# A change to a kernel

A Trainium2 kernel in raw Bass. Each change is traced through the code before it is run; then its result is given, and at the end why.

## The inputs

From the reference program:

~~~python
D_MODEL = 2048
BATCH = 1
SEQ = 256
DEPTH = 2
DEC_BATCH = 1
DEC_SEQ = 64
PAST_LEN = 128
CHUNK = 64
N_META = 16
ROPE_THETA = 10000.0
EPS = 1e-6
Q_BLOCK = 128
N_AB = (DEPTH + 1) // 2
N_CD = DEPTH // 2
A_HEADS = 8
A_KV_HEADS = 2
A_HEAD_DIM = D_MODEL // 2 // A_HEADS
IDX_HEADS = 16
IDX_DIM = 64
TOPK_MAX = 256
B_HEADS = 8
B_Q_RANK = D_MODEL // 4
B_KV_RANK = D_MODEL // 8
B_NOPE = 128
B_ROPE = 64
B_V = D_MODEL // 2 // B_HEADS
C_WIDTH = D_MODEL // 2
C_BLOCKS = 8
C_BLOCK = C_WIDTH // C_BLOCKS
CONV_W = 4
RG_C = 8.0
D_HEADS = 4
D_KDIM = D_MODEL // 2 // D_HEADS
D_VDIM = 256
D_FF = 4 * D_MODEL
AB_SPLITS = [A_HEADS * A_HEAD_DIM, A_KV_HEADS * A_HEAD_DIM, A_KV_HEADS * A_HEAD_DIM,
             IDX_HEADS * IDX_DIM, IDX_DIM, IDX_HEADS, B_Q_RANK, B_KV_RANK, B_ROPE]
AB_IN = sum(AB_SPLITS)
AB_OUT = A_HEADS * A_HEAD_DIM + B_HEADS * B_V
CD_SPLITS = [C_WIDTH, C_WIDTH, D_HEADS * D_KDIM, D_HEADS * D_KDIM, D_HEADS * D_VDIM, D_HEADS * D_VDIM]
~~~

The reference program's inputs, by name, type and shape:

~~~text
x_prompt: float32 [1, 256, 2048]
x_sample: float32 [1, 64, 2048]
cache_a_k: float32 [1, 1, 128, 2, 128]
cache_a_v: float32 [1, 1, 128, 2, 128]
cache_a_kidx: float32 [1, 1, 128, 64]
cache_b_latent: float32 [1, 1, 128, 256]
cache_b_krope: float32 [1, 1, 128, 64]
state_c_conv: float32 [1, 1, 3, 1024]
state_c_h: float32 [1, 1, 1024]
state_d_s: float32 [1, 1, 4, 256, 256]
meta_tokens: float32 [16, 2048]
norm_mix: float32 [2, 2048]
norm_mlp: float32 [2, 2048]
ab_w_in: float32 [1, 2048, 3472]
ab_w_out: float32 [1, 2048, 2048]
a_q_norm: float32 [1, 128]
a_k_norm: float32 [1, 128]
b_q_lat_norm: float32 [1, 512]
b_w_uq: float32 [1, 512, 1536]
b_kv_lat_norm: float32 [1, 256]
b_w_ukv: float32 [1, 256, 2048]
b_qn_norm: float32 [1, 128]
b_qr_norm: float32 [1, 64]
b_kn_norm: float32 [1, 128]
b_kr_norm: float32 [1, 64]
cd_w_in: float32 [1, 2048, 6144]
cd_w_out: float32 [1, 2048, 2048]
c_conv_w: float32 [1, 4, 1024]
c_conv_b: float32 [1, 1024]
c_gate_a_w: float32 [1, 8, 128, 128]
c_gate_a_b: float32 [1, 1024]
c_gate_x_w: float32 [1, 8, 128, 128]
c_gate_x_b: float32 [1, 1024]
c_lambda: float32 [1, 1024]
d_out_norm: float32 [1, 256]
mlp_w_up: float32 [2, 2048, 8192]
mlp_w_down: float32 [2, 8192, 2048]
~~~

## The kernel

This version passes the check below. Parts that the changes do not touch are left out, as marked.

~~~python
from contextlib import ExitStack
import numpy as np
import concourse.bass as bass
from concourse import mybir
F32 = mybir.dt.float32
F32R = mybir.dt.float32r
ACT = mybir.ActivationFunctionType
ALU = mybir.AluOpType
P = 128
D = 2048
KT = D // P
NS_TOK, NMETA, SEQ = 64, 16, 256
TP = NMETA + SEQ
T = NS_TOK + TP
PAST = 128
KEYS = PAST + T
CHUNK = 64
EPS = 1e-6
UNIT = 1024
CU = 8
NR = 4
U_ABIN, N_ABIN = 0, 7
U_UQ = U_ABIN + CU * N_ABIN
U_KN = U_UQ + 6
U_V = U_KN + 2
U_ABOUT = U_V + 2
U_MLP0 = U_ABOUT + 4 * CU
U_CDIN, N_CDIN = U_MLP0 + 32 * CU, 12
GATE_CHUNKS, GATE_AT = (2, 3, 4, 5), 7
U_CDOUT = U_CDIN + N_CDIN * CU + len(GATE_CHUNKS)
U_MLP1 = U_CDOUT + 4 * CU
N_UNITS = U_MLP1 + 32 * CU
G_ABIN = 0
G_ABOUT = G_ABIN + N_ABIN
G_MLP0 = G_ABOUT + 4
G_CDIN = G_MLP0 + 32
G_CDOUT = G_CDIN + N_CDIN
G_MLP1 = G_CDOUT + 4
G_END = G_MLP1 + 32
KA, KK, WI, QI, CKV, VA, CQ, QA = 0, 2, 3, 4, 12, 14, 16, 20
CX, CG, DK, DQ, DV, DG = 0, 8, 16, 24, 32, 40
# ... lines 42 to 44 left out
SEG = [0, 208, 416, 752]
# ... lines 46 to 58 left out
NGAIN = _n
# ... lines 60 to 66 left out
        self.eng, self.sem, self.n = eng, sem, 0
# ... lines 68 to 73 left out
    def link(self, ins):
        self.need(self.mark(ins))
def build(nc, x_in, wstream, gains_in, cst_in, tabs_in, adm_in, ret_in, decq_in,
# ... lines 77 to 79 left out
    with ctx:
        def sem(name):
            return ctx.enter_context(nc.semaphore(name))
# ... lines 83 to 89 left out
        def place(name, shape, offset, dt=F32):
            size = int(np.prod(shape[1:])) * 4
            assert offset % 32 == 0 and offset + size <= end, (name, offset, size, end)
            return nc.alloc_sbuf_tensor_at(name, shape, dt, offset=offset)
        TB = T * 4
        x = keep("x", [P, KT, T])
        stage = keep("stage", [P, NR, UNIT])
# ... lines 97 to 101 left out
        rstd = keep("rstd", [P, T])
        gains = keep("gains", [P, NGAIN])
# ... lines 104 to 112 left out
        ident, swap, ones, pairs = (cst[:, i, :] for i in range(4))
        decq = place("decq", [P, 4, NS_TOK], tab_at + 2 * TB)
        A = cur[0]
        xh = place("xh", [P, KT, T], A, F32R)
        xl = place("xl", [P, KT, T], A + KT * TB, F32R)
        moh = place("moh", [P, KT, T], A, F32R)
        mol = place("mol", [P, KT, T], A + KT * TB, F32R)
        qlath = place("qlath", [P, 4, T], A, F32R)
        qlatl = place("qlatl", [P, 4, T], A + KT * TB, F32R)
        lath = place("lath", [P, 2, KEYS], A + 8 * TB, F32R)
        latl = place("latl", [P, 2, KEYS], A + 8 * TB + 2 * KEYS * 4, F32R)
# ... lines 124 to 127 left out
        B = A + 2 * KT * TB
# ... lines 129 to 156 left out
        hh = place("hh", [P, 16, T], B, F32R)
        hl = place("hl", [P, 16, T], B + 16 * TB, F32R)
        mt1 = place("mt1", [P, 4, T], B + 32 * TB)
        mt2 = place("mt2", [P, 4, T], B + 36 * TB)
# ... lines 161 to 166 stand in the diff
        G1 = (C1 + 2 * (T + 6) * 4 + 31) // 32 * 32
        xc = place("xc", [P, 2, T], G1)
        xch = place("xch", [P, 2, T], G1 + 2 * TB, F32R)
        xcl = place("xcl", [P, 2, T], G1 + 4 * TB, F32R)
        rg = place("rg", [P, 2, T], G1 + 6 * TB)
        ig = place("ig", [P, 2, T], G1 + 8 * TB)
# ... lines 173 to 185 left out
        PS = ctx.enter_context(nc.psum_tensor("PS", [P, 8, 512], F32))
        def gcol(name, i=0, rows=slice(0, P)):
            c = GAIN[name] + i
            return gains[rows, c:c + 1]
        stage_full = [sem(f"stage_full{i}") for i in range(NR)]
        hi_ready = sem("hi_ready")
        lo_ready = sem("lo_ready")
# ... lines 193 to 199 stand in the diff
        ssq_ready, ssum_done, rms_ready = sem("ssq_ready"), sem("ssum_done"), sem("rms_ready")
        dchain, achain, pchain = sem("dchain"), sem("achain"), sem("pchain")
        hh_ready, hl_ready, hsq_done = sem("hh_ready"), sem("hl_ready"), sem("hsq_done")
# ... lines 203 to 243 left out
        doh_ready, dol_ready = sem("doh_ready"), sem("dol_ready")
        block = ctx.enter_context(nc.Block())
        zt4 = zt[:].rearrange("p (c m) t -> p c m t", m=4)
        cosb = tab[:, 0, :].unsqueeze(1).to_broadcast([P, 2, T])
        sinb = tab[:, 1, :].unsqueeze(1).to_broadcast([P, 2, T])
        def halves(k):
            t0 = (DK, DQ)[k // 2] + 4 * (k % 2)
            v = z2[:, t0:t0 + 4, :].rearrange("p (h e) t -> p h e t", e=2)
# ... lines 252 to 264 stand in the diff
                    sp.dma_start(stage[:, s, :], wstream[i * NR + s]).then_inc(stage_full[s], 16)
            for u in range(N_UNITS // NR * NR, N_UNITS):
                sp.wait_ge(lo_ready, u - NR + 1)
                sp.dma_start(stage[:, u % NR, :], wstream[u]).then_inc(stage_full[u % NR], 16)
        @block.scalar
        def _(act):
            ch = Chain(act, achain)
            def split(u, i=None, per=0):
                s = u % NR
                act.wait_ge(stage_full[s], at(i, 16 * per // NR, 16 * (u // NR + 1)))
# ... lines 275 to 298 stand in the diff
                for s in range(8 + 3):
                    if s < 8:
# ... lines 301 to 307 left out
                    if 2 <= s < 10:
# ... lines 309 to 312 left out
                        act.activation(pta[:, g % 2], PS[:, 4, :].rearrange("p (a b) -> p a b", a=4),
                                       ACT.Copy).then_inc(pta_ready, 1)
                    if s >= 3:
                        g = g0 + s - 3
# ... lines 317 to 323 stand in the diff
                        g = 16 * L + c
# ... lines 325 to 350 stand in the diff
            act.dma_start(kA[:, :, 0:PAST], past_k).then_inc(past_in, 16)
# ... lines 352 to 360 stand in the diff
            act.activation(spt[:, 1, :], spt[:, 0, :], ACT.Exp, scale=-1.0).then_inc(sp_exp, 1)
            def ab_piece(g, j):
                if g == 1:
                    if j == 4:
                        act.wait_ge(evac, 1)
                        act.activation(sq4[:, 0:3], zt[:, 0:3, :], ACT.Square).then_inc(k_sq, 1)
# ... lines 367 to 370 left out
                    if j == 8:
                        act.wait_ge(k_psum, 1)
                        act.activation(wiT[:].rearrange("p a b -> p (a b)"), PS[:, 0, 0:48],
                                       ACT.Copy).then_inc(tok_copied, 1)
                for n, (gc, k) in enumerate(IDX_AT):
                    if (g, j) == (gc, k + 4):
                        for h in (2 * n, 2 * n + 1):
# ... lines 378 to 382 left out
                            act.activation(rt[:, h % 2, 416:752], PS[:, b + 1, 0:336], ACT.Relu,
                                           scale=1.0 / 32).then_inc(relu_ready, 1)
# ... lines 385 to 435 left out
            for c in range(2):
# ... lines 437 to 440 left out
                act.activation(k4, PS[:, 0:4, 0:KEYS], ACT.Copy).then_inc(kn_raw, 1)
                split(U_KN + 4 + c)
                act.wait_ge(kn_raw, c + 1)
                act.activation(sqk[:, c], k4, ACT.Square).then_inc(kn_sq, 1)
            for c in range(2):
                act.wait_ge(unit_done, U_V + c + 1)
                dst = vB[:, :, 512 * c:512 * c + 512]
                act.activation(dst[0:80, 1, :], PS[0:80, 1, :], ACT.Copy)
                act.activation(dst[:, 0, :], PS[:, 0, :], ACT.Copy)
                act.activation(dst[:, 2:4, :], PS[:, 2:4, :], ACT.Copy).then_inc(qkv_evac, 1)
                split(U_V + 4 + c)
                if c == 0:
                    act.wait_ge(kn_ms, 1)
                    act.activation(sdk[0:8], PS[0:8, 4, 0:KEYS], ACT.Sqrt, bias=gcol("eps", rows=slice(0, 8))
# ... lines 455 to 468 stand in the diff
                    if j == 4:
                        act.wait_ge(evac, G_CDIN + 1 + g // 2)
# ... lines 471 to 475 left out
                        src = z2[:, CX + 2 * g:CX + 2 * g + 2, :]
                        act.activation(cxp[:, :, 0:3], cstate[:, 2 * g:2 * g + 2, :], ACT.Copy)
                        act.activation(cxp[:, :, 3:3 + NS_TOK], src[:, :, 0:NS_TOK], ACT.Copy)
                        act.activation(cxp[:, :, 6 + NS_TOK:], src[:, :, NS_TOK:], ACT.Copy).then_inc(cx_copied, 1)
                    if j == 8:
                        act.wait_ge(xc_ready, 4 * g + 4)
                        act.activation(xch[:], xc[:], ACT.Copy).then_inc(xch_ready, 1)
                    if j == 11:
# ... lines 484 to 487 left out
                        for n in range(4):
                            dst, bias = (rg, "ga_b") if n < 2 else (ig, "gx_b")
# ... lines 490 to 492 left out
                if 0 <= g < 4:
                    if j == 5:
                        act.wait_ge(gate_ready, 4 * g + 4)
                        act.wait_ge(sp_ready, 2)
                        for n in range(2):
                            act.activation(av[:, n, :], rg[:, n, :], ACT.Exp,
                                           scale=sp8[:, 1, 2 * g + n:2 * g + n + 1]).then_inc(exp_ready, 1)
                        for n in range(2):
                            act.activation(tv[:, n, :], rg[:, n, :], ACT.Tanh,
                                           scale=sp8[:, 0, 2 * g + n:2 * g + n + 1]).then_inc(tanh_ready, 1)
                    if j == 6:
                        act.wait_ge(exp_ready, 2 * g + 2)
                        act.wait_ge(tanh_ready, 2 * g + 2)
                        act.activation(rg[:], av[:], ACT.Square).then_inc(asq_ready, 1)
                    if j == 9:
                        act.wait_ge(w_ready, g + 1)
                        act.activation(tv[:], tv[:], ACT.Sqrt).then_inc(sqrt_ready, 1)
                if c == 6 and j == 10:
                    act.wait_ge(gelu_in, 1)
                    act.activation(t1[:, 0:4], t1[:, 0:4], ACT.Sigmoid, scale=2 * 0.7978845608028654)
                if c == 6 and j == 11:
                    act.activation(t1[:, 4:8], t1[:, 4:8], ACT.Sigmoid,
# ... lines 515 to 521 stand in the diff
                    tokens_first(0)
            def tokens_first(h):
# ... lines 524 to 526 left out
                kd = [gains[r, GAIN["kdec"] + 3 * h + t:GAIN["kdec"] + 3 * h + t + 1]
# ... lines 528 to 532 left out
                act.activation(vtok[:, h % 2, 1:3, :], PS[:, 5, :].rearrange("p (a b) -> p a b", a=2),
                               ACT.Copy).then_inc(ktok_ready, 1)
            for c in range(N_CDIN):
                u0, n = cd_chunk(c)
# ... lines 537 to 542 left out
            act.activation(sgd[:, 0:4], z2[:, DG:DG + 4, :], ACT.Sigmoid).then_inc(silu_sig, 1)
            for h in range(4):
# ... lines 545 to 547 left out
                act.activation(osq[:], PS[:, 1:3, 0:T], ACT.Square).then_inc(osq_ready, 1)
# ... lines 549 to 551 left out
                act.activation(so[:, 2 + h % 2], PS[:, 4, :].rearrange("p (a b) -> p a b", a=2),
                               ACT.Copy).then_inc(st_prompt, 1)
                act.wait_ge(oms_psum, h + 1)
                act.activation(osd[:], PS[:, 3, 0:T], ACT.Sqrt, scale=1.0 / 256,
                               bias=gcol("eps")).then_inc(osd_ready, 1)
                if h == 0:
                    act.activation(sgd[:, 4:8], z2[:, DG + 4:DG + 8, :], ACT.Sigmoid).then_inc(silu_sig, 1)
# ... lines 559 to 570 stand in the diff
            mlp_last(U_MLP1, G_MLP1, 1)
        @block.vector
        def _(dve):
            ch = Chain(dve, dchain)
            def split(u, i=None, per=0):
                s = u % NR
# ... lines 577 to 607 stand in the diff
                    if s < 8:
# ... lines 609 to 612 left out
                        for q in range(3):
                            src = PS[:, 2 * (g % 2) + q // 2, SEG[q] - 416 * (q // 2):SEG[q + 1] - 416 * (q // 2)]
# ... lines 615 to 635 left out
                    if s >= 3:
                        g = g0 + s - 3
                        dve.wait_ge(moh_ready, g + 1)
# ... lines 639 to 668 stand in the diff
            ch.link(dve.reciprocal(z_, z_))
            ch.link(dve.tensor_tensor(z_, z_, u_, ALU.mult))
            ch.link(dve.tensor_tensor(z2_, z_, z_, ALU.mult))
            ch.link(dve.tensor_scalar(u_, z2_, 1.0 / 17, 1.0 / 15, ALU.mult, ALU.add))
            for k in (13, 11, 9, 7, 5, 3, 1):
                ch.link(dve.tensor_tensor(u_, u_, z2_, ALU.mult))
# ... lines 675 to 836 left out
            dve.tensor_tensor(q4, q4, rbq[:], ALU.add).then_inc(qb_turned, 1)
            dve.wait_ge(kn_sd, 1)
            dve.reciprocal(sdk[0:8], sdk[0:8]).then_inc(kn_rinv, 1)
            split(U_KN + 7)
            for c in range(2):
                dve.wait_ge(kn_bc, c + 1)
                k4 = kn[:, 4 * c:4 * c + 4, :]
                dve.scalar_tensor_tensor(k4, k4, gcol("kn"), PS[:, 4 * (1 - c):4 * (1 - c) + 4, 0:KEYS], ALU.mult,
# ... lines 845 to 865 stand in the diff
                if 0 <= g < 4:
                    if 5 <= j <= 8:
# ... lines 868 to 874 left out
                        for n in range(2):
                            for a, b, off in parts:
                                dst, src = xc[:, n, a:b], cxp[:, n, a + off + k:b + off + k]
# ... lines 878 to 903 left out
                if 7 <= c <= 10:
                    k = c - 7
                    x1, x2 = halves(k)
                    if j == 5:
# ... lines 908 to 910 left out
                        dve.wait_ge(evac, G_CDIN + (6, 6, 8, 8)[k])
                        dve.tensor_tensor(rr[:, 0], x1, cosb, ALU.mult)
                    if j == 6:
                        dve.tensor_tensor(rr[:, 1], x2, sinb, ALU.mult).then_inc(rope2_d, 1)
                    if j == 9:
                        dve.wait_ge(rope2_d, 2 * k + 1)
                        dve.wait_ge(rope2_p, 2 * k + 1)
                        dve.tensor_tensor(x1, rr[:, 0], rr[:, 1], ALU.subtract).then_inc(rope2_d, 1)
                    if j == 10:
                        dve.wait_ge(rope2_d, 2 * k + 2)
            for c in range(N_CDIN):
                u0, n = cd_chunk(c)
                for j in range(NR, n + NR):
                    split(u0 + j)
# ... lines 925 to 932 stand in the diff
                if c == 0:
# ... lines 934 to 936 left out
                dve.wait_ge(unit_done, u0 + n)
                dve.tensor_tensor(z24[:, c], banks(G_CDIN + c), rstd4, ALU.mult).then_inc(evac, 1)
# ... lines 939 to 947 left out
            for h in range(4):
# ... lines 949 to 951 left out
                dve.scalar_tensor_tensor(so[:, h % 2], s0[:, :, h, :], float(np.float32(GAMMA[h] ** NS_TOK)),
                                         PS[:, 0, :].rearrange("p (a b) -> p a b", a=2),
                                         ALU.mult, ALU.add).then_inc(st_sample, 1)
# ... lines 955 to 959 left out
                ch.link(e)
                dve.wait_ge(silu_ready, h // 2 + 1)
                dg = z2[:, DG + 2 * h:DG + 2 * h + 2, :]
                dve.tensor_tensor(dg, dg, osq[:], ALU.mult).then_inc(od_ready, 1)
                if h < 3:
                    state_queries(h + 1)
# ... lines 966 to 996 stand in the diff
                    if need:
                        need(k)
# ... lines 999 to 1006 stand in the diff
            def need_x(n):
                return lambda k: pe.wait_ge(xl_ready, 16 * n + 2 * k + 2)
            def sum_squares(n):
                def f(k=5):
                    if k != 5:
                        return
                    pe.wait_ge(ssq_ready, n + 1)
# ... lines 1014 to 1020 stand in the diff
                for s in range(8 + 3):
                    if s < 8:
# ... lines 1023 to 1025 left out
                        for q, (t0, k0, k1) in enumerate(QT):
# ... lines 1027 to 1042 left out
                    if s >= 3:
# ... lines 1044 to 1049 left out
                        for q, (t0, t1_) in enumerate(QN):
                            out = PS[:, 6 + g % 2, t0:t1_]
                            n = t1_ - t0
                            full = {0: [(0, 0)], 1: [(1, 2)], 2: [(2, 2), (3, 3)]}[q]
                            pe.matmul(out, values(h, 1)[0:80], ptb[0:80, g % 2, q, 0:n], start=True,
                                      stop=False)
                            for a, (slot, k) in enumerate(full):
# ... lines 1057 to 1063 stand in the diff
            def spread(out, j, rows):
                return pe.matmul(out, ident[0:8, j:j + 1].to_broadcast([8, P]), rows, start=True, stop=True)
            def ab_side(g):
                def hook(k):
                    bank = 4 * (1 - g % 2)
                    if (g, k) == (1, 1):
                        pe.wait_ge(evac, 1)
# ... lines 1071 to 1198 left out
            for c in range(2):
                spread_qb(c)
                u = U_KN + c
                pe.wait_ge(lo_ready, u + 1)
# ... lines 1203 to 1209 stand in the diff
            values_b(0)
            pe.wait_ge(kn_sq, 2)
            pe.wait_ge(qb_turned, 3)
            for j in range(8):
                mm = pe.matmul(PS[0:8, 4, 0:KEYS], sel("sel128", j), sqk[:, j // 4, j % 4, :], start=j == 0,
# ... lines 1215 to 1232 left out
            with pe.Fori(0, 2) as i:
                for c in range(2):
                    chunk(U_ABOUT + CU * c, G_ABOUT + c, moh, mol, i, 2 * CU, 2)
            def mlp(n, u_mlp, g_mlp, L, whole):
                def body(f):
                    for c in range(4):
                        if whole and c == 1:
# ... lines 1240 to 1248 stand in the diff
            mlp(1, U_MLP0, G_MLP0, 0, True)(0)
            with pe.Fori(1, 4) as f:
                mlp(1, U_MLP0, G_MLP0, 0, False)(f)
# ... lines 1252 to 1264 left out
            for c in range(N_CDIN):
                g = G_CDIN + c
                u0, nu = cd_chunk(c)
# ... lines 1268 to 1301 left out
            for h in range(4):
# ... lines 1303 to 1348 left out
                pe.wait_ge(osq_ready, h + 1)
                for e in range(2):
# ... lines 1351 to 1363 stand in the diff
        @block.gpsimd
# ... lines 1365 to 1381 stand in the diff
            outs = [0]
            def send(dst, src):
                pool.dma_start(dst, src).then_inc(out_s, 16)
# ... lines 1385 to 1391 stand in the diff
            e.then_inc(pair_ready, 1)
            pool.wait_ge(k_turned, 2)
            pool.wait_ge(pad_zero, 1)
            pool.wait_ge(past_in, 80)
            for slot, (src, dst) in enumerate(((0, 0), (0, 32), (32, 0), (32, 32))):
# ... lines 1397 to 1402 left out
            pool.wait_ge(evac, 4)
# ... lines 1404 to 1408 left out
            sum_squares(1)
            sum_squares(2)
            pool.wait_ge(mol_ready, 16)
# ... lines 1412 to 1418 stand in the diff
                pool.tensor_copy(clast[:, :, e, :], z2[:, CX:CX + 8, c - 3:c]).then_inc(clast_ready, 1)
            pool.wait_ge(clast_ready, 2)
            pool.dma_start(conv_out, clast[:]).then_inc(conv_outs, 16)
            cg = z2[:, CG:CG + 8, :]
# ... lines 1423 to 1426 left out
            pool.wait_ge(evac, G_CDIN + 4)
# ... lines 1428 to 1447 left out
            for k in range(4):
                x1, x2 = halves(k)
# ... lines 1450 to 1458 left out
            pool.wait_ge(dol_ready, 1)
# ... lines 1460 to 1463 left out
            for r in range(2):
                pool.wait_ge(silu_sig, r + 1)
                dg = z2[:, DG + 4 * r:DG + 4 * r + 4, :]
                pool.tensor_tensor(dg, dg, sgd[:, 4 * r:4 * r + 4], ALU.mult).then_inc(silu_ready, 1)
# ... lines 1468 to 1472 left out
                    send_state(pool, h - 1, so, s_out, st_sample, st_prompt, st_out)
            send_state(pool, 3, so, s_out, st_sample, st_prompt, st_out)
# ... lines 1475 to 1482 stand in the diff
def send_state(pool, h, so, s_out, st_sample, st_prompt, st_out):
    pool.wait_ge(st_sample, h + 1)
# ... lines 1485 to 1512 left out
    for q, (t0, k0, k1) in enumerate(QT):
# ... lines 1514 to 1536 left out
def kernel(**inputs):
# ... lines 1538 to 1548 left out
    x_in = tok.T.reshape(KT, P, T).transpose(1, 0, 2)
# ... lines 1550 to 1585 left out
    wstream = np_.concatenate(
        [units(abin), units(uqp), units(np_.ascontiguousarray(ukv[:, :, :128]).reshape(256, 1024)),
         units(np_.ascontiguousarray(ukv[:, :, 128:]).reshape(256, 1024)), units(a["ab_w_out"][0])]
        + mlp_units(0) + pieces + [units(a["cd_w_out"][0])] + mlp_units(1), 0)
# ... lines 1590 to 1599 left out
    gains = np_.concatenate(
# ... lines 1601 to 1632 left out
    y, k, v, lat = rows(o["y"]), rows(o["k"]), rows(o["v"]), rows(o["lat"])
# ... lines 1634 to 1640 stand in the diff
                lat[sl][None, None], krope[sl][None, None],
# ... lines 1642 to 1644 left out
    return tuple(np_.ascontiguousarray(z) for z in res)
~~~

## The check

Each version is built for the chip and then run in the instruction-level simulator with its race detector on. The run must end, and the outputs must be finite and agree with the reference within bounds. A version can fail by a data race, a semaphore race, a deadlock, NaN or inf, wrong values, a read of memory that it has not written, or a refusal by the build. The simulator fills memory that was never written with NaN and refuses most reads of bytes that still belong to an earlier tile. The race detector takes semaphore waits and drains, with what follows from them, as order. Queue order serves between TensorE's matmuls and transposes, except in the row-tile case below; on another engine it does not order a compute instruction's write after an earlier compute instruction's read, whatever the distance. It also counts as data races, when nothing orders them, two engines on one PSUM bank and 32-partition quadrant, reads included; two matmuls from different row tiles of one tiling mode into one bank and quadrant; and two Pool instructions in which different Q7 cores both read or both write the same 16 partitions, the cores being counted from each operand's start partition. A wait on an engine's compute instruction covers its earlier compute instructions. Most reads of SBUF or PSUM bytes last written under another tensor's name are refused, padding included.

## Change 1, to the kernel above

~~~diff
--- before.py
+++ after.py
@@ -161,6 +161,7 @@
         ssq = place("ssq", [P, 4, T], W)
         sst = place("sst", [P, 4, T], W + 4 * TB)
         z2 = place("z2", [P, 48, T], B)
+        xs = place("xs", [P, KT, NS_TOK], B + DG * TB)
         t1 = place("t1", [P, 8, T], B + DG * TB)
         C1 = B + 48 * TB
         cxp = place("cxp", [P, 2, T + 6], C1)
@@ -193,7 +194,8 @@
         unit_done = sem("unit_done")
         evac = sem("evac")
         const_in = sem("const_in")
-        x_in_s = sem("x_in_s")
+        x_in_s, gains_in_s = sem("x_in_s"), sem("gains_in_s")
+        x_moved = sem("x_moved")
         past_in = sem("past_in")
         pad_zero = sem("pad_zero")
         xh_ready, xl_ready = sem("xh_ready"), sem("xl_ready")
@@ -252,13 +254,21 @@
             return v[:, :, 0, :], v[:, :, 1, :]
         X_FINAL = [0, G_MLP0, G_CDIN, G_MLP1]
         NORM_G = [G_ABIN, G_MLP0, G_CDIN, G_MLP1]
+        ALL, LIVE = slice(0, T), slice(NMETA, T)
+        COLS = [ALL, ALL, ALL, LIVE]
+        MOVES = ((slice(0, NS_TOK), slice(NMETA, NMETA + NS_TOK)), (slice(NMETA + NS_TOK, T),) * 2)
         def SB(n):
             return 4 * (1 - NORM_G[n] % 2) + 3
         IDX_AT = [(3, 4), (3, 5), (3, 6)] + [(4, k) for k in range(5)]
         @block.sync
         def _(sp):
-            for s in range(NR):
-                sp.dma_start(stage[:, s, :], wstream[s]).then_inc(stage_full[s], 16)
+            sp.dma_start(gains[:], gains_in).then_inc(gains_in_s, 16)
+            for what in ("w0", "x0", "w1", "x1", "w2", "w3", "x2", "x3"):
+                s = int(what[1])
+                if what[0] == "w":
+                    sp.dma_start(stage[:, s, :], wstream[s]).then_inc(stage_full[s], 16)
+                else:
+                    sp.dma_start(x[:, 4 * s:4 * s + 4], x_in[:, 4 * s:4 * s + 4]).then_inc(x_in_s, 16)
             with sp.Fori(1, N_UNITS // NR) as i:
                 for s in range(NR):
                     sp.wait_ge(lo_ready, i * NR + (s + 1 - NR))
@@ -275,24 +285,32 @@
                 if u >= NR:
                     act.wait_ge(unit_done, at(i, per, u - NR + 1))
                 act.activation(w_hi[:, s, :], stage[:, s, :], ACT.Copy).then_inc(hi_ready, 1)
-            def step(u0, i=None, per=0, last=False, hook=None):
+            def step(u0, i=None, per=0, last=False, hook=None, each=None):
                 for k in range(NR, CU + (0 if last else NR)):
                     split(u0 + k, i, per)
                     if hook and k == NR + 5:
                         hook()
-            def norm_prep(n):
-                if n == 0:
-                    act.wait_ge(x_in_s, 16)
-                    act.wait_ge(const_in, 48)
-                else:
-                    act.wait_ge(evac, X_FINAL[n])
-                for t in range(KT):
-                    act.activation(xh[:, t, :], x[:, t, :], ACT.Copy,
+                    if each:
+                        each(k)
+            def norm_tiles(n, t0, t1):
+                cs = COLS[n]
+                for t in range(t0, t1):
+                    act.activation(xh[:, t, cs], x[:, t, cs], ACT.Copy,
                                    scale=gcol("norm", 16 * n + t)).then_inc(xh_ready, 1)
+            def norm_ahead(n):
+                def f(k):
+                    if k == NR:
+                        act.wait_ge(evac, X_FINAL[n] - 1)
+                    if k < NR + 6:
+                        norm_tiles(n, 2 * (k - NR), 2 * (k - NR) + 2)
+                return f
+            def norm_rest(n):
+                act.wait_ge(evac, X_FINAL[n])
+                norm_tiles(n, 12, KT)
             def rms(n):
                 def f():
                     act.wait_ge(ssum_done, n + 1)
-                    act.activation(rstd[:], PS[:, SB(n), 0:T], ACT.Sqrt, scale=1.0 / D,
+                    act.activation(rstd[:, COLS[n]], PS[:, SB(n), COLS[n]], ACT.Sqrt, scale=1.0 / D,
                                    bias=gcol("eps")).then_inc(rms_ready, 1)
                 return f
             def attend(g0, h0):
@@ -317,7 +335,8 @@
                         act.wait_ge(o_psum, g + 1)
                         act.activation(moh[:, h0 + s - 3, :], PS[:, 6 + g % 2, 0:T],
                                        ACT.Copy).then_inc(moh_ready, 1)
-            def mlp(n, u_mlp, g_mlp, L, whole):
+            def mlp(n, u_mlp, g_mlp, L, whole, ahead=None):
+                cs = COLS[n]
                 def body(f):
                     for c in range(4):
                         step(u_mlp + CU * c, f, 64, hook=rms(n) if whole and c == 0 else None)
@@ -325,26 +344,25 @@
                         act.wait_ge(evac, at(f, 8, g_mlp + c + 1))
                         if not (whole and c == 0 and L == 0):
                             act.wait_ge(hl_ready, at(f, 4, g))
-                        act.activation(mt2[:], mt1[:], ACT.Square).then_inc(hsq_done, 1)
+                        act.activation(mt2[:, :, cs], mt1[:, :, cs], ACT.Square).then_inc(hsq_done, 1)
                         act.wait_ge(hsq_done, at(f, 4, g + 1))
-                        act.activation(hh[:, 4 * c:4 * c + 4, :], mt2[:], ACT.Copy).then_inc(hh_ready, 1)
+                        act.activation(hh[:, 4 * c:4 * c + 4, cs], mt2[:, :, cs], ACT.Copy).then_inc(hh_ready, 1)
                     for c in range(4):
-                        step(u_mlp + 32 + CU * c, f, 64)
+                        step(u_mlp + 32 + CU * c, f, 64, each=ahead if c == 3 else None)
                 return body
             def mlp_last(u_mlp, g_mlp, L):
                 f = 3
+                cs = LIVE
                 for c in range(4):
                     step(u_mlp + 64 * f + CU * c)
                     g = 16 * L + 4 * f + c
                     act.wait_ge(evac, g_mlp + 8 * f + c + 1)
                     act.wait_ge(hl_ready, g)
-                    act.activation(mt2[:], mt1[:], ACT.Square).then_inc(hsq_done, 1)
+                    act.activation(mt2[:, :, cs], mt1[:, :, cs], ACT.Square).then_inc(hsq_done, 1)
                     act.wait_ge(hsq_done, g + 1)
-                    act.activation(hh[:, 4 * c:4 * c + 4, :], mt2[:], ACT.Copy).then_inc(hh_ready, 1)
+                    act.activation(hh[:, 4 * c:4 * c + 4, cs], mt2[:, :, cs], ACT.Copy).then_inc(hh_ready, 1)
                 for c in range(4):
                     step(u_mlp + 64 * f + 32 + CU * c, last=c == 3)
-            act.dma_start(x[:], x_in).then_inc(x_in_s, 16)
-            act.dma_start(gains[:], gains_in).then_inc(const_in, 16)
             act.dma_start(cst[:], cst_in).then_inc(const_in, 16)
             act.dma_start(tab[:], tabs_in[:, 0:4, :]).then_inc(const_in, 16)
             act.dma_start(adm[:], adm_in).then_inc(past_in, 16)
@@ -352,9 +370,13 @@
             act.dma_start(kk[:, 0:PAST], past_kk).then_inc(past_in, 16)
             act.dma_start(vA[:, 0, :], past_v).then_inc(past_in, 16)
             act.dma_start(lat[:, :, 0:PAST], past_lat).then_inc(past_in, 16)
-            for u in range(NR):
-                split(u)
-            norm_prep(0)
+            act.wait_ge(gains_in_s, 16)
+            for u, i in ((0, 0), (1, 1), (2, None), (3, 2), (None, 3)):
+                if u is not None:
+                    split(u)
+                if i is not None:
+                    act.wait_ge(x_in_s, 16 * (i + 1))
+                    norm_tiles(0, 4 * i, 4 * i + 4)
             lam = gains[:, GAIN["lam"]:GAIN["lam"] + 8]
             act.activation(spt[:, 0, :], lam, ACT.Abs).then_inc(sp_abs, 1)
             act.wait_ge(sp_abs, 1)
@@ -455,14 +477,14 @@
                                    ).then_inc(kn_sd, 1)
             act.wait_ge(kn_turned, 2)
             attend(8, 8)
-            with act.Fori(0, 2) as i:
-                for c in range(2):
-                    step(U_ABOUT + CU * c, i, 2 * CU)
-            norm_prep(1)
+            for c in range(4):
+                step(U_ABOUT + CU * c, each=norm_ahead(1) if c == 3 else None)
+            norm_rest(1)
             mlp(1, U_MLP0, G_MLP0, 0, True)(0)
-            with act.Fori(1, 4) as f:
+            with act.Fori(1, 3) as f:
                 mlp(1, U_MLP0, G_MLP0, 0, False)(f)
-            norm_prep(2)
+            mlp(1, U_MLP0, G_MLP0, 0, False, norm_ahead(2))(3)
+            norm_rest(2)
             def gate_piece(c, j):
                 g = c - 2
                 if 0 <= g < 4:
@@ -515,7 +537,9 @@
                                    scale=2 * 0.7978845608028654).then_inc(gelu_sig, 1)
                 if c == 11 and j == 8:
                     act.wait_ge(outc_ready, 1)
-                    act.activation(moh[:, 0:8, :], z2[:, CG:CG + 8, :], ACT.Copy).then_inc(doh_ready, 1)
+                    for src, dst in MOVES:
+                        e = act.activation(moh[:, 0:8, dst], z2[:, CG:CG + 8, src], ACT.Copy)
+                    e.then_inc(doh_ready, 1)
                 if c == 11 and j == 10:
                     act.wait_ge(rope2_d, 8)
                     act.wait_ge(rope2_p, 8)
@@ -559,12 +583,13 @@
                 if h < 3:
                     tokens_first(h + 1)
                 act.wait_ge(od_ready, h + 1)
-                act.activation(moh[:, 8 + 2 * h:10 + 2 * h, :], z2[:, DG + 2 * h:DG + 2 * h + 2, :],
-                               ACT.Copy).then_inc(doh_ready, 1)
-            with act.Fori(0, 2) as i:
-                for c in range(2):
-                    step(U_CDOUT + CU * c, i, 2 * CU)
-            norm_prep(3)
+                for src, dst in MOVES:
+                    e = act.activation(moh[:, 8 + 2 * h:10 + 2 * h, dst], z2[:, DG + 2 * h:DG + 2 * h + 2, src],
+                                       ACT.Copy)
+                e.then_inc(doh_ready, 1)
+            for c in range(4):
+                step(U_CDOUT + CU * c, each=norm_ahead(3) if c == 3 else None)
+            norm_rest(3)
             mlp(3, U_MLP1, G_MLP1, 1, True)(0)
             with act.Fori(1, 3) as f:
                 mlp(3, U_MLP1, G_MLP1, 1, False)(f)
@@ -577,31 +602,40 @@
                 dve.wait_ge(hi_ready, at(i, per, u + 1))
                 dve.tensor_tensor(w_lo[:, s, :], stage[:, s, :], w_hi[:, s, :].bitcast(F32),
                                   ALU.subtract).then_inc(lo_ready, 1)
-            def step(u0, i=None, per=0, last=False):
+            def step(u0, i=None, per=0, last=False, each=None):
                 for k in range(NR, CU + (0 if last else NR)):
                     split(u0 + k, i, per)
-            def norm_prep(n):
-                if n:
-                    dve.wait_ge(evac, X_FINAL[n])
-                for t in range(KT):
+                    if each:
+                        each(k)
+            def norm_tiles(n, t0, t1):
+                cs = COLS[n]
+                for t in range(t0, t1):
                     dve.wait_ge(xh_ready, 16 * n + t + 1)
-                    dve.scalar_tensor_tensor(xl[:, t, :], x[:, t, :], gcol("norm", 16 * n + t),
-                                             xh[:, t, :].bitcast(F32), ALU.mult,
+                    dve.scalar_tensor_tensor(xl[:, t, cs], x[:, t, cs], gcol("norm", 16 * n + t),
+                                             xh[:, t, cs].bitcast(F32), ALU.mult,
                                              ALU.subtract).then_inc(xl_ready, 1)
+            def norm_ahead(n):
+                def f(k):
+                    if k < NR + 6:
+                        norm_tiles(n, 2 * (k - NR), 2 * (k - NR) + 2)
+                return f
+            def norm_rest(n):
+                dve.wait_ge(evac, X_FINAL[n])
+                norm_tiles(n, 12, KT)
             def rms(n):
                 dve.wait_ge(rms_ready, n + 1)
-                ch.link(dve.reciprocal(rstd[:], rstd[:]))
+                ch.link(dve.reciprocal(rstd[:, COLS[n]], rstd[:, COLS[n]]))
             rstd4 = rstd[:].unsqueeze(1).to_broadcast([P, 4, T])
-            def banks(g):
+            def banks(g, cs=ALL):
                 b = 4 * (g % 2)
-                return PS[:, b:b + 4, 0:T]
+                return PS[:, b:b + 4, cs]
             def take_scaled(u0, g, dst, i=None, su=0, sg=0):
                 dve.wait_ge(unit_done, at(i, su, u0 + CU))
                 dve.tensor_tensor(dst, banks(g), rstd4, ALU.mult).then_inc(evac, 1)
-            def take_added(u0, g, dst, i=None, su=0, sg=0):
+            def take_added(u0, g, c, cs, i=None, su=0):
                 dve.wait_ge(unit_done, at(i, su, u0 + CU))
-                dve.tensor_tensor(dst, banks(g), dst, ALU.add).then_inc(evac, 1)
-            x4 = x[:].rearrange("p (c m) t -> p c m t", m=4)
+                dst = x[:, 4 * c:4 * c + 4, cs]
+                dve.tensor_tensor(dst, banks(g, cs), dst, ALU.add).then_inc(evac, 1)
             z24 = z2[:].rearrange("p (c m) t -> p c m t", m=4)
             def attend(g0, h0, bias, scale):
                 for s in range(8 + 3):
@@ -639,30 +673,36 @@
                         dve.tensor_tensor(mol[:, h0 + s - 3, :], PS[:, 6 + g % 2, 0:T],
                                           moh[:, h0 + s - 3, :].bitcast(F32),
                                           ALU.subtract).then_inc(mol_ready, 1)
-            def take_up(u0, g, c, f, whole, L):
+            def take_up(u0, g, c, f, whole, L, cs):
                 dve.wait_ge(unit_done, at(f, 64, u0 + CU))
                 if not (whole and c == 0 and L == 0):
                     dve.wait_ge(hh_ready, at(f, 4, 16 * L + c))
-                dve.scalar_tensor_tensor(mt1[:], banks(g), 0.0, rstd4, ALU.max, ALU.mult).then_inc(evac, 1)
-            def low_h(c, f, L):
+                dve.scalar_tensor_tensor(mt1[:, :, cs], banks(g, cs), 0.0,
+                                         rstd[:, cs].unsqueeze(1).to_broadcast([P, 4, cs.stop - cs.start]),
+                                         ALU.max, ALU.mult).then_inc(evac, 1)
+            def low_h(c, f, L, cs):
                 dve.wait_ge(hh_ready, at(f, 4, 16 * L + c + 1))
-                dve.tensor_tensor(hl[:, 4 * c:4 * c + 4, :], mt2[:], hh[:, 4 * c:4 * c + 4, :].bitcast(F32),
+                dve.tensor_tensor(hl[:, 4 * c:4 * c + 4, cs], mt2[:, :, cs], hh[:, 4 * c:4 * c + 4, cs].bitcast(F32),
                                   ALU.subtract).then_inc(hl_ready, 1)
-            def mlp(n, u_mlp, g_mlp, L, whole, last=False):
+            def mlp(n, u_mlp, g_mlp, L, whole, last=False, ahead=None):
+                cs = COLS[n]
                 def body(f):
                     for c in range(4):
                         step(u_mlp + CU * c, f, 64)
                         if whole and c == 0:
                             rms(n)
-                        take_up(u_mlp + CU * c, g_mlp + c, c, f, whole, L)
-                        low_h(c, f, L)
+                        take_up(u_mlp + CU * c, g_mlp + c, c, f, whole, L, cs)
+                        low_h(c, f, L, cs)
                     for c in range(4):
-                        step(u_mlp + 32 + CU * c, f, 64, last=last and c == 3)
-                        take_added(u_mlp + 32 + CU * c, g_mlp + c, x4[:, c], f, 64)
+                        step(u_mlp + 32 + CU * c, f, 64, last=last and c == 3, each=ahead if c == 3 else None)
+                        take_added(u_mlp + 32 + CU * c, g_mlp + c, c, cs, f, 64)
                 return body
-            for u in range(NR):
-                split(u)
-            norm_prep(0)
+            dve.wait_ge(gains_in_s, 16)
+            for u, i in ((0, 0), (1, 1), (2, None), (3, 2), (None, 3)):
+                if u is not None:
+                    split(u)
+                if i is not None:
+                    norm_tiles(0, 4 * i, 4 * i + 4)
             u_, z_, z2_ = spt[:, 1, :], spt[:, 2, :], spt[:, 3, :]
             dve.wait_ge(sp_exp, 1)
             ch.link(dve.tensor_scalar(z_, u_, 2.0, None, ALU.add))
@@ -845,21 +885,21 @@
                                          ALU.mult).then_inc(kn_turned, 1)
             dve.wait_ge(kn_turned, 2)
             attend(8, 8, adm, 192 ** -0.5)
-            with dve.Fori(0, 2) as i:
-                for c in range(2):
-                    step(U_ABOUT + CU * c, i, 2 * CU)
-                    take_added(U_ABOUT + CU * c, G_ABOUT + c, x4[:, i * 2 + c], i, 2 * CU)
-            norm_prep(1)
+            for c in range(4):
+                step(U_ABOUT + CU * c, each=norm_ahead(1) if c == 3 else None)
+                take_added(U_ABOUT + CU * c, G_ABOUT + c, c, ALL)
+            norm_rest(1)
             mlp(1, U_MLP0, G_MLP0, 0, True)(0)
-            with dve.Fori(1, 4) as f:
+            with dve.Fori(1, 3) as f:
                 mlp(1, U_MLP0, G_MLP0, 0, False)(f)
+            mlp(1, U_MLP0, G_MLP0, 0, False, ahead=norm_ahead(2))(3)
             def state_queries(h):
                 if h >= 2:
                     dve.wait_ge(do_psum, h - 1)
                 q8 = z2[:, DQ + 2 * h:DQ + 2 * h + 2, 0:NS_TOK]
                 dve.tensor_tensor(qd[:, h % 2], q8, decq[:, h, :].unsqueeze(1).to_broadcast([P, 2, NS_TOK]),
                                   ALU.mult).then_inc(qd_ready, 1)
-            norm_prep(2)
+            norm_rest(2)
             parts = ((0, NS_TOK, 0), (NS_TOK, T, 3))
             def gate_piece(c, j):
                 g = c - 2
@@ -925,8 +965,10 @@
                     gate_piece(c, j)
                     if c == 11 and j == 9:
                         dve.wait_ge(doh_ready, 1)
-                        dve.tensor_tensor(mol[:, 0:8, :], z2[:, CG:CG + 8, :], moh[:, 0:8, :].bitcast(F32),
-                                          ALU.subtract).then_inc(dol_ready, 1)
+                        for src, dst in MOVES:
+                            e = dve.tensor_tensor(mol[:, 0:8, dst], z2[:, CG:CG + 8, src],
+                                                  moh[:, 0:8, dst].bitcast(F32), ALU.subtract)
+                        e.then_inc(dol_ready, 1)
                     if c == 11 and j == 10:
                         dve.wait_ge(dol_ready, 1)
                         state_queries(0)
@@ -966,31 +1008,32 @@
                     decayed_scores(h + 1)
                 dve.wait_ge(doh_ready, h + 2)
                 dve.wait_ge(od_ready, h + 1)
-                dve.tensor_tensor(mol[:, 8 + 2 * h:10 + 2 * h, :], dg,
-                                  moh[:, 8 + 2 * h:10 + 2 * h, :].bitcast(F32),
-                                  ALU.subtract).then_inc(dol_ready, 1)
-            with dve.Fori(0, 2) as i:
-                for c in range(2):
-                    step(U_CDOUT + CU * c, i, 2 * CU)
-                    take_added(U_CDOUT + CU * c, G_CDOUT + c, x4[:, i * 2 + c], i, 2 * CU)
-            norm_prep(3)
+                for src, dst in MOVES:
+                    e = dve.tensor_tensor(mol[:, 8 + 2 * h:10 + 2 * h, dst], dg[:, :, src],
+                                          moh[:, 8 + 2 * h:10 + 2 * h, dst].bitcast(F32), ALU.subtract)
+                e.then_inc(dol_ready, 1)
+            dve.wait_ge(x_moved, 1)
+            for c in range(4):
+                step(U_CDOUT + CU * c, each=norm_ahead(3) if c == 3 else None)
+                take_added(U_CDOUT + CU * c, G_CDOUT + c, c, LIVE)
+            norm_rest(3)
             mlp(3, U_MLP1, G_MLP1, 1, True)(0)
             with dve.Fori(1, 3) as f:
                 mlp(3, U_MLP1, G_MLP1, 1, False)(f)
             mlp(3, U_MLP1, G_MLP1, 1, False, last=True)(3)
         @block.tensor
         def _(pe):
-            def product(u, j, kt, rh, rl, first, last, bank0, m=4, i=None, su=0, width=T):
+            def product(u, j, kt, rh, rl, first, last, bank0, m=4, cols=ALL):
                 s = u % NR
                 for o in range(m):
                     c = 512 * j + P * o
                     wh, wl = w_hi[:, s, c:c + P], w_lo[:, s, c:c + P]
-                    out = PS[:, bank0 + o, 0:width]
+                    out = PS[:, bank0 + o, cols]
                     pe.matmul(out, wh, rh, start=first, stop=False)
                     pe.matmul(out, wh, rl, start=False, stop=False)
                     mm = pe.matmul(out, wl, rh, start=False, stop=last)
                 return mm
-            def chunk(u0, g, xh, xl, i=None, su=0, sg=0, need=None, hook=None):
+            def chunk(u0, g, xh, xl, i=None, su=0, sg=0, need=None, hook=None, cs=ALL):
                 if g >= 2 or i is not None:
                     pe.wait_ge(evac, at(i, sg, g - 1))
                 for k in range(CU):
@@ -999,8 +1042,8 @@
                     pe.wait_ge(lo_ready, at(i, su, u0 + k + 1))
                     for j in range(2):
                         kt = 2 * k + j
-                        mm = product(u0 + k, j, kt, xh[:, kt, :], xl[:, kt, :], kt == 0, kt == KT - 1,
-                                     4 * (g % 2))
+                        mm = product(u0 + k, j, kt, xh[:, kt, cs], xl[:, kt, cs], kt == 0, kt == KT - 1,
+                                     4 * (g % 2), cols=cs)
                     mm.then_inc(unit_done, 1)
                     if hook:
                         hook(k)
@@ -1014,7 +1057,7 @@
                     if n:
                         pe.wait_ge(evac, NORM_G[n])
                     for j in range(4):
-                        mm = pe.matmul(PS[:, SB(n), 0:T], ones, ssq[:, j, :], start=j == 0, stop=j == 3)
+                        mm = pe.matmul(PS[:, SB(n), COLS[n]], ones, ssq[:, j, COLS[n]], start=j == 0, stop=j == 3)
                     mm.then_inc(ssum_done, 1)
                 return f
             def attend(g0, scores, values):
@@ -1057,7 +1100,7 @@
                                 mm = pe.matmul(out, values(h, k), pta[:, g % 2, slot, 0:n], start=False,
                                                stop=a == len(full) - 1)
                         mm.then_inc(o_psum, 1)
-            pe.wait_ge(const_in, 48)
+            pe.wait_ge(const_in, 32)
             def sel(kind, j):
                 c = GAIN[kind] + 7 - j
                 return gains[:, c:c + 8]
@@ -1203,7 +1246,7 @@
                 if c:
                     pe.wait_ge(kn_raw, c)
                 for j in range(2):
-                    mm = product(u, j, j, lath[:, j, :], latl[:, j, :], j == 0, j == 1, 0, width=KEYS)
+                    mm = product(u, j, j, lath[:, j, :], latl[:, j, :], j == 0, j == 1, 0, cols=slice(0, KEYS))
                 mm.then_inc(unit_done, 1)
             spread_qb(2)
             pe.wait_ge(kn_raw, 2)
@@ -1240,9 +1283,9 @@
                             pe.wait_ge(rms_ready, n + 1)
                         chunk(u_mlp + CU * c, g_mlp + c, xh, xl, f, 64, 8,
                               need=need_x(n) if whole and c == 0 else None,
-                              hook=sum_squares(n) if whole and c == 0 else None)
+                              hook=sum_squares(n) if whole and c == 0 else None, cs=COLS[n])
                     for c in range(4):
-                        chunk(u_mlp + 32 + CU * c, g_mlp + 4 + c, hh, hl, f, 64, 8,
+                        chunk(u_mlp + 32 + CU * c, g_mlp + 4 + c, hh, hl, f, 64, 8, cs=COLS[n],
                               need=(lambda k: pe.wait_ge(hl_ready, at(f, 4, 16 * L + k // 2 + 1)))
                               if c == 0 else None)
                 return body
@@ -1351,13 +1394,13 @@
                     mm = pe.matmul(PS[:, 3, 0:T], ones, osq[:, e, :], start=e == 0, stop=e == 1)
                 mm.then_inc(oms_psum, 1)
             pe.wait_ge(st_prompt, 4)
-            chunk(U_CDOUT, G_CDOUT, moh, mol, need=lambda k: pe.wait_ge(dol_ready, max(1, k - 2)))
+            chunk(U_CDOUT, G_CDOUT, moh, mol, need=lambda k: pe.wait_ge(dol_ready, max(1, k - 2)), cs=LIVE)
             pe.wait_ge(od_ready, 4)
             pe.wait_ge(st_sample, 4)
-            chunk(U_CDOUT + CU, G_CDOUT + 1, moh, mol)
+            chunk(U_CDOUT + CU, G_CDOUT + 1, moh, mol, cs=LIVE)
             with pe.Fori(1, 2) as i:
                 for c in range(2):
-                    chunk(U_CDOUT + CU * c, G_CDOUT + c, moh, mol, i, 2 * CU, 2)
+                    chunk(U_CDOUT + CU * c, G_CDOUT + c, moh, mol, i, 2 * CU, 2, cs=LIVE)
             mlp(3, U_MLP1, G_MLP1, 1, True)(0)
             with pe.Fori(1, 4) as f:
                 mlp(3, U_MLP1, G_MLP1, 1, False)(f)
@@ -1365,17 +1408,18 @@
         def _(pool):
             ch = Chain(pool, pchain)
             def sum_squares(n):
-                if n == 0:
-                    pool.wait_ge(x_in_s, 16)
-                else:
-                    pool.wait_ge(evac, X_FINAL[n])
+                cs = COLS[n]
                 for g in range(4):
-                    xs = x[:, 4 * g:4 * g + 4, :]
+                    if n == 0:
+                        pool.wait_ge(x_in_s, 16 * (g + 1))
+                    else:
+                        pool.wait_ge(evac, X_FINAL[n] - 3 + g)
+                    xg = x[:, 4 * g:4 * g + 4, cs]
                     if g == 0:
-                        ch.link(pool.tensor_tensor(ssq[:], xs, xs, ALU.mult))
+                        ch.link(pool.tensor_tensor(ssq[:, :, cs], xg, xg, ALU.mult))
                     else:
-                        ch.link(pool.tensor_tensor(sst[:], xs, xs, ALU.mult))
-                        e = pool.tensor_tensor(ssq[:], ssq[:], sst[:], ALU.add)
+                        ch.link(pool.tensor_tensor(sst[:, :, cs], xg, xg, ALU.mult))
+                        e = pool.tensor_tensor(ssq[:, :, cs], ssq[:, :, cs], sst[:, :, cs], ALU.add)
                         if g < 3:
                             ch.link(e)
                 e.then_inc(ssq_ready, 1)
@@ -1385,7 +1429,7 @@
                 outs[0] += 16
             pool.memset(kpad[:], 0.0).then_inc(pad_zero, 1)
             sum_squares(0)
-            pool.wait_ge(const_in, 48)
+            pool.wait_ge(const_in, 32)
             for j in range(4):
                 e = pool.tensor_copy(pairrow[0:8, j].rearrange("p (r e f) -> p r e f", r=2, e=2),
                                      ident[0:8, 2 * j:2 * j + 2].unsqueeze(1).unsqueeze(3).to_broadcast([8, 2, 2, 32]))
@@ -1412,7 +1456,11 @@
             pool.dma_start(tab[:, 0:2, :], tabs_in[:, 4:6, :]).then_inc(tab2_in, 16)
             pool.dma_start(decq[:], decq_in).then_inc(tab2_in, 16)
             pool.dma_start(cstate[:], conv_in).then_inc(cx_in, 16)
-            pool.wait_ge(evac, G_CDIN)
+            pool.wait_ge(ssum_done, 3)
+            pool.wait_ge(xl_ready, 48)
+            ch.link(pool.tensor_copy(xs[:], x[:, :, MOVES[0][0]]))
+            pool.tensor_copy(x[:, :, MOVES[0][1]], xs[:]).then_inc(x_moved, 1)
+            pool.wait_ge(x_moved, 1)
             pool.memset(cxp[:, :, 3 + NS_TOK:6 + NS_TOK], 0.0).then_inc(cx_zero, 1)
             pool.wait_ge(evac, G_CDIN + 2)
             for e, c in enumerate((NS_TOK, T)):
@@ -1475,8 +1523,9 @@
             for h in range(2):
                 pool.wait_ge(st_out[h], 64)
             sum_squares(3)
-            pool.wait_ge(evac, G_END)
-            send(y_out, x[:])
+            for c in range(4):
+                pool.wait_ge(evac, G_END - 3 + c)
+                send(y_out[:, 4 * c:4 * c + 4], x[:, 4 * c:4 * c + 4])
             pool.wait_ge(out_s, outs[0])
             pool.wait_ge(conv_outs, 16)
             pool.wait_ge(h_outs, 16)
@@ -1634,7 +1683,7 @@
     kk = o["kk"].T
     kidx = np_.concatenate([kk[:, 0:32], kk[:, 64:96]], 1)
     krope = np_.concatenate([kk[:, 32:64], kk[:, 96:128]], 1)
-    res = [y[NS_TOK + NMETA:][None], y[:NS_TOK][None]]
+    res = [y[NS_TOK + NMETA:][None], y[NMETA:NMETA + NS_TOK][None]]
     for g, sl in ((1, slice(NS_TOK, T)), (0, slice(0, NS_TOK))):
         n = TP if g else NS_TOK
         res += [k[sl].reshape(1, 1, n, 2, P), v[sl].reshape(1, 1, n, 2, P), kidx[sl][None, None],
~~~

### Trace

1. The hunks, in order.
- `xs` is placed at `B + DG * TB`, sharing bytes with `t1` and with z2 tiles 40 and up. New semaphores are `gains_in_s` and `x_moved`.
- SP issues gains, four weight units and four x quarters. The x quarters all increment `x_in_s`.
- ACT and DVE gain `norm_tiles`, `norm_ahead` and `norm_rest`. Norm 3, MLP1 and CD-out use columns 16:336 (`LIVE`).
- ABOUT and CDOUT loops are unrolled on ACT and DVE, and MLP0's last trip is peeled.
- `moh`/`mol` are written through `MOVES`, shifting columns 0:64 to 16:80.
- PE `product` and `chunk` take column slices, and `const_in` drops from 48 to 32.
- Pool: `sum_squares` waits per group, x is moved through `xs`, and y goes out in four DMAs. The host reads `y[16:80]`.

2. Does `norm_ahead(3)` write `xh` over `moh` while PE still reads it? Both start at A, with equal tile pitch. In the last CDOUT chunk, `split(u0 + k)` waits `unit_done >= u0+k-3` first. At k=4 unit u0 (kt 0 and 1) is done, and the hook writes tiles 0 and 1. At k=9 unit u0+5 is done (kt 10 and 11), and tiles 10 and 11 are written. Tiles 12 to 15 wait for `evac >= X_FINAL`. DVE's `xl` follows `xh_ready`, so `mol` is covered by the same units. The `unit_done` wait in `split` closes this.

3. Is x final when read ahead? At k=4 ACT waits `evac >= X_FINAL[n] - 1`, so chunks 0 to 2, tiles 0 to 11, are added. The hook reads exactly 0..11. DVE rereads its own sums only after `xh_ready`, which follows that wait. For norm 2 the chunk is a down-projection reading `hh`, so `xh` is already free. Closed.

4. Can this deadlock? DVE does `take_added` for c=2 before its c=3 step. PE's c=3 units 0..3 were split during the c=2 step. ACT's wait is therefore met by work already issued. DVE's c=3 hook waits for `xh_ready`, which ACT supplies after the same split. `norm_rest` follows `take_added` for c=3 on DVE. No cycle appears.

5. The move of x. Pool waits `ssum_done >= 3` and `xl_ready >= 48`. The latter covers DVE's reads and, through `xh_ready`, ACT's reads. Pool's squares finished before `ssq_ready`, hence before `ssum_done`. Source 0:64 and destination 16:80 overlap, but `xs` stands between them and `ch.link` orders the two copies. DVE waits for `x_moved` before adding `LIVE`. The removed `evac, G_CDIN` wait is still made as the last wait of `sum_squares(2)`: X_FINAL[2]-3+3.

6. The bytes of `xs`. It takes 16*64*4 = 4096 bytes, about 3.05 TB from B+40TB. `mt2` ends at B+40TB, so it is missed. `xs` is written and read under its own name, and Pool waits `x_moved` before going on. The later `t1` and z2 lines are partly left out; Pool's consumption of `xs` precedes its gelu work in program order, behind that wait.

7. Columns. `hh`, `hl`, `mt1`, `mt2`, `rstd`, `ssq`, `xh` and `xl` are written on 16:336 for n=3, and PE reads only `LIVE`. PSUM outputs are columns 16:336 (320 fp32, within one bank), starting 64 bytes in. y columns 0:16 carry old x values, written and finite, and the host skips them. Sample tokens are at 16:80 and sequence tokens at 80:336, matching `y[NS_TOK + NMETA:]`. `MOVES` agrees with this, and its increment on the second instruction covers the first.

8. Lost constant waits. ACT formerly waited `const_in` 48, and DVE inherited it. Now PE waits 32 (`cst` and `tab`) before its first matmul, so anything following `unit_done` has it. Gains are waited on by ACT and DVE. PE's first chunk follows `xl_ready`, which carries the gains wait. Closed for the printed readers.

9. Pool's earlier squares. `sum_squares(1)` starts group 0 at `evac` G_ABOUT+1. That chunk contracts all 16 `moh` tiles, so attention is done. The previous reader of `ssq` on PE finished long before. Links separate each write of `sst` from the preceding add. Closed.

10. Loading x. SP runs: `for what in ("w0", "x0", "w1", "x1", "w2", "w3", "x2", "x3")`, with no wait anywhere inside. The x DMAs each do `.then_inc(x_in_s, 16)`, so four can be in flight on one semaphore. ACT waits `x_in_s, 16 * (i + 1)`, namely 16, 32, 48 and 64, and Pool likewise waits 16 to 64. Only 64 is the full total. Does the SP queue order make 16 mean x0? The Trainium skill's page on DMA says completion is not FIFO per issuing engine. It also says that with two DMAs in flight on one semaphore, early engine completions of the later one can fill the count before the earlier has landed. It asks for one semaphore per in-flight slot.

11. Is anything else ordering x0 before x1's increments? The interleaved weights use `stage_full[s]`, and SP does not wait for them. ACT's `split(0)` wait concerns w0 only. At `x_in_s >= 16`, tiles 0..3 are read by `xh` activations although part of the count may come from x1, x2 or x3. The 32 and 48 waits have the same defect. Elsewhere the printed code keeps to totals (`const_in` 32, `past_in` 80, `out_s` at `outs[0]`) or to one semaphore per slot (`stage_full`). The suspicion stands.

12. Weighing. The aliasing of `xh` over `moh`, the move of x and the column restriction close. The one remaining fault is the partial wait on a semaphore shared by four concurrent DMAs, present from the first norm tiles on every schedule. It is a wait that different increments can meet, so a semaphore race is forecast ahead of any data consequence. The remaining doubt is whether the detector accepts same-queue DMAs as ordered.

Verdict before the run: it fails with a semaphore race (chance of passing: 24 in 100).

### Result

The version failed with a semaphore race.

~~~text
SemaphoreRace: Activation (I-204) waits for semaphore $109 x_in_s >= 16, which can be met by SP (I-135) (incremented it to 16) and also by SP (I-141) (incremented it to 64): on hardware the wait may pass after either.
~~~

## Trying a fix

Step 10 found this: the message's Activation wait `x_in_s >= 16` is the ACT wait at i = 0, met by either of two SP increments. Each quarter needs its own semaphore, waited on at 16. The Pool waits in `sum_squares(0)` carry the same slip.

~~~diff
--- before.py
+++ after.py
@@ -195,5 +195,5 @@
         evac = sem("evac")
         const_in = sem("const_in")
-        x_in_s, gains_in_s = sem("x_in_s"), sem("gains_in_s")
+        x_in_s, gains_in_s = [sem(f"x_in_s{i}") for i in range(4)], sem("gains_in_s")
         x_moved = sem("x_moved")
         past_in = sem("past_in")
@@ -269,5 +269,5 @@
                     sp.dma_start(stage[:, s, :], wstream[s]).then_inc(stage_full[s], 16)
                 else:
-                    sp.dma_start(x[:, 4 * s:4 * s + 4], x_in[:, 4 * s:4 * s + 4]).then_inc(x_in_s, 16)
+                    sp.dma_start(x[:, 4 * s:4 * s + 4], x_in[:, 4 * s:4 * s + 4]).then_inc(x_in_s[s], 16)
             with sp.Fori(1, N_UNITS // NR) as i:
                 for s in range(NR):
@@ -376,5 +376,5 @@
                     split(u)
                 if i is not None:
-                    act.wait_ge(x_in_s, 16 * (i + 1))
+                    act.wait_ge(x_in_s[i], 16)
                     norm_tiles(0, 4 * i, 4 * i + 4)
             lam = gains[:, GAIN["lam"]:GAIN["lam"] + 8]
@@ -1412,5 +1412,5 @@
                 for g in range(4):
                     if n == 0:
-                        pool.wait_ge(x_in_s, 16 * (g + 1))
+                        pool.wait_ge(x_in_s[g], 16)
                     else:
                         pool.wait_ge(evac, X_FINAL[n] - 3 + g)
~~~

Each quarter's semaphore now has one DMA, so 16 is its full total and names that quarter alone. DVE follows through `xh_ready`. The patch adds three semaphores, and room for them is likely. The larger doubt is a fault this early stop hid, above all in the move through `xs`, whose neighbours are partly left out, or in a dropped constant wait. Chance of passing: 80 in 100.

The patched version passed the check.

The run confirms that the patch cures the fault: one producer per count, with the interleaved loads and quarter-wise start kept and nothing given up. Of the Pool waits in `sum_squares(0)`, the fourth, at 64, already asked for the total; only 16, 32 and 48 carried the slip. No run tested the Pool hunk alone, and the patched version was not run on a chip. The doubts about `xs` and the constant waits did not show as failures.

## Why change 1 failed

The deciding rule, in the message and in the Trainium skill's DMA page, is that a partial count on a semaphore shared by DMAs in flight does not say which of them has landed.

The old kernel loaded x with a single DMA, whose 16 was the total.

The values on a chip could be wrong too: the page reports stale partitions observed on trn2 in one test program for this pattern, so `xh` or `ssq` could be built from unloaded x. That harm was not run here.

The trace in hindsight. The forecast was right, by the right cause; steps 10 and 11 decided it. The recounts of `past_in` 80 (five DMAs) and `const_in` 32 (two DMAs) hold. The doubt left in step 12, whether the detector takes same-queue DMAs as ordered, is settled for their semaphore increments: it does not. Step 6 rested partly on left-out lines, the later uses of `t1`, and step 8 answered only for the printed readers of the constants; the patched version keeps those parts unchanged and passes. Step 9 took the earlier reader of `ssq` on PE as finished "long before" without a wait quoted. No second fault showed.

To carry over. When several DMAs share one semaphore with no waits between them, check that every wait asks for the full total. To wait for a part, give each piece its own semaphore, or issue the pieces that the wait does not count only after that wait or after the counted ones have landed.
